# A change to a kernel

A Trainium2 kernel in Tile for eight cores. Each change is traced through the code before it is run; then its result is given, and at the end why.

## The inputs

From the reference program:

~~~python
D_MODEL = 2048
BATCH = 1
SEQ = 256
DEPTH = 1
SCONV_DIM = D_MODEL // 2
CONV_K = 3
POOL_DIM = D_MODEL // 2
POOL_WINDOWS = (2, 4, 8, 16)
POOL_GROUPS = len(POOL_WINDOWS)
POOL_GROUP_DIM = POOL_DIM // POOL_GROUPS
ATT_HEADS = 8
HEAD_DIM = 128
ATT_DIM = ATT_HEADS * HEAD_DIM
MOBA_BLOCK = 256
MOBA_TOPK = 3
QUERY_CHUNK = 32
N_BRANCH = 3
IN_DIM = 3 * SCONV_DIM + POOL_DIM + 3 * ATT_DIM + N_BRANCH * D_MODEL
D_FF = 5632
RMS_EPS = 1e-6
kernel_name = 'hybrid_conv_pool_moba_macaron'
_drawn_inputs = setup_float32
def setup_float32(seed: int = 0) -> dict:
    key = jax.random.key(0)
    ks = jax.random.split(key, 20)
    f32 = jnp.float32
    def w(k, shape, fan_in):
        return jax.random.normal(k, shape, f32) * (fan_in ** -0.5)
    def gain(k, shape, noise):
        return 1.0 + noise * jax.random.normal(k, shape, f32)
    L = DEPTH
    return {
        'x': jax.random.normal(ks[0], (BATCH, SEQ, D_MODEL), f32),
        'ffn1_norm': gain(ks[1], (L, D_MODEL), 0.05),
        'ffn1_w_in': w(ks[2], (L, D_MODEL, 2 * D_FF), D_MODEL),
        'ffn1_w_out': w(ks[3], (L, D_FF, D_MODEL), D_FF),
        'mix_norm': gain(ks[4], (L, D_MODEL), 0.05),
        'mix_w_in': w(ks[5], (L, D_MODEL, IN_DIM), D_MODEL),
        'conv_w': w(ks[6], (L, CONV_K, SCONV_DIM), CONV_K),
        'conv_w_out': w(ks[7], (L, SCONV_DIM, D_MODEL), SCONV_DIM),
        'pool_w': w(ks[8], (L, POOL_GROUPS, POOL_GROUP_DIM, POOL_GROUP_DIM), POOL_GROUP_DIM),
        'pool_scale': gain(ks[9], (L, POOL_DIM), 0.1),
        'pool_w_out': w(ks[10], (L, POOL_DIM, D_MODEL), POOL_DIM),
        'attn_w_out': w(ks[11], (L, ATT_DIM, D_MODEL), ATT_DIM),
        'mix_w_out': w(ks[12], (L, D_MODEL, D_MODEL), D_MODEL),
        'ffn2_norm': gain(ks[13], (L, D_MODEL), 0.05),
        'ffn2_w_in': w(ks[14], (L, D_MODEL, 2 * D_FF), D_MODEL),
        'ffn2_w_out': w(ks[15], (L, D_FF, D_MODEL), D_FF),
        'final_norm': gain(ks[16], (D_MODEL,), 0.05),
    }
def setup_float32(seed=0):
    import zlib
    import numpy as np
    out = dict(_drawn_inputs(seed))
    spreads = {}
    factors = {'ffn2_norm': 3.404}
    for name, (base, spread) in spreads.items():
        noise = np.random.default_rng([zlib.crc32(name.encode()), seed]).standard_normal(out[name].shape)
        drawn = base * np.exp(spread * noise) if base else spread * noise
        out[name] = __import__('jax').numpy.asarray(drawn.astype(out[name].dtype))
    for name, factor in factors.items():
        out[name] = (out[name] * factor).astype(out[name].dtype)
    return out
def setup_inputs():
    return {k: jnp.asarray(v).astype(jnp.bfloat16) for k, v in setup_float32(0).items()}
~~~

## The kernel

This version passes the check below.

~~~python
import numpy as np
import ml_dtypes
import concourse.bass as bass
from concourse import mybir
from concourse.masks import make_identity
BF = mybir.dt.bfloat16
F32 = mybir.dt.float32
I32 = mybir.dt.int32
ACT = mybir.ActivationFunctionType
ALU = mybir.AluOpType
AX = mybir.AxisListType
ALL8 = ("core_a", "core_b", "hbm")
GROUPS = [list(range(8))]
EPS = 1e-6
WINDOW = 2.5
WINDOW_FIRST = 3.0
WINDOW_LAST = 2.1
WINDOW_D2 = 2.3
def input_shard_spec():
    return {
        "ffn1_w_out": (None, ALL8, None),
        "ffn2_w_out": (None, None, ALL8),
        "final_norm": (ALL8,),
        "mix_w_out": (None, ALL8, None),
        "conv_w": (None, None, ("core_a", "core_b")),
        "conv_w_out": (None, None, ALL8),
        "pool_w_out": (None, None, ALL8),
        "attn_w_out": (None, None, ALL8),
        "pool_w": (None, ("core_a", "core_b"), None, "hbm"),
        "pool_scale": (None, ALL8),
    }
def _tables():
    q = np.arange(128)
    db = (q[:, None] + 128) - np.arange(256)[None, :]
    dist = np.where(db >= 0, -db, -1e30).astype(np.float32)
    bb = np.zeros((8, 128, 640), np.float32)
    inv = np.zeros((8, 24), np.float32)
    for r in range(8):
        bb[r, :, :256] = dist
        w = (2, 4, 8, 16)[r // 2]
        cnt = np.minimum(np.arange(256) + 1, w).astype(np.float32)
        inv[r, :17] = 1.0 / cnt[:17]
        for g in range(2):
            slope = 2.0 ** -(r // 2 * 2 + g + 1)
            inv[r, 17 + g] = 128.0 ** -0.5 / slope
            inv[r, 19 + g] = slope
        inv[r, 21 + r % 2] = 1.0
        s = q[:, None]
        win = ((s <= q[None, :]) & (s > q[None, :] - w)).astype(np.float32)
        for h in range(2):
            bb[r, :, 256 + 128 * h:384 + 128 * h] = win - np.eye(128) * cnt[None, 128 * h:128 * h + 128]
        bb[r, :, 512:] = ((s - 128) > q[None, :] - w).astype(np.float32)
    bb = bb.astype(ml_dtypes.bfloat16)
    return bb, inv
def _pos(k):
    return 8 * (k % 2) + k // 2
def _tile_at(pos):
    return 2 * (pos % 8) + pos // 8
def kernel(tc, ins, outs):
    nc = tc.nc
    x = ins["x"]
    out = outs[0]
    bb_np, inv_np = _tables()
    bb_d = nc.inline_tensor(bb_np, name="bbtab")
    inv_d = nc.inline_tensor(inv_np, name="invtab")
    with (
        tc.sbuf_pool(name="wpool", bufs=1) as wp,
        tc.sbuf_pool(name="cpool", bufs=1) as cp,
        tc.sbuf_pool(name="apool", bufs=2) as ap,
        tc.sbuf_pool(name="spool", bufs=2) as sp,
        tc.psum_pool(name="psum", bufs=8) as pp,
    ):
        def bank(shape=(128, 512), dt=F32):
            return pp.tile(list(shape), dt, name="pb", tag="pb")
        xt = [wp.tile([128, 2048], BF, name="xtok%d" % h, tag=t) for h, t in enumerate(("w_pool_w_out", "w_g"))]
        vecs = cp.tile([128, 128], BF, name="vecs")
        vec0 = cp.tile([16, 128], BF, name="vec0")
        epst = cp.tile([128, 1], F32, name="epst")
        ones = cp.tile([128, 128], BF, name="ones")
        ident = cp.tile([128, 128], BF, name="ident")
        nc.vector.memset(ones[:], 1.0 / 2048)
        nc.vector.memset(epst[:], EPS)
        nc.vector.memset(vecs[:], 0.0)
        make_identity(nc, ident[:])
        for h in range(2):
            if h == 1:
                nc.sync.dma_start(out=vec0[:], in_=ins["ffn1_norm"][0, :].rearrange("(t p) -> t p", p=128))
            for j in range(2):
                (nc.sync, nc.scalar)[j].dma_start(out=xt[h][:, j * 1024:(j + 1) * 1024], in_=x[0, h * 128:(h + 1) * 128, j * 1024:(j + 1) * 1024])
        pid = nc.sync.partition_id()
        for i, n in enumerate(("mix_norm", "ffn2_norm")):
            nc.gpsimd.dma_start(out=vecs[16 * i:16 * i + 16, :], in_=ins[n][0, :].rearrange("(t p) -> t p", p=128))
        for g in range(2):
            nc.gpsimd.dma_start(out=vecs[64 + 3 * g:67 + 3 * g, :], in_=ins["conv_w"][0, :, 128 * g:128 * g + 128])
        nc.gpsimd.dma_start(out=vecs[70:71, :], in_=ins["pool_scale"][:, :])
        wq = []
        window = [WINDOW_FIRST]
        def wdma(out, in_, us):
            d = nc.sync.dma_start(out=out, in_=in_)
            flight = 0.0
            for p, c in reversed(wq):
                flight += c
                if flight > window[0]:
                    tc.add_manual_dep(d.ins, p.ins.name, mybir.DependencyInfo(mybir.DependencyClass.Sync, mybir.DependencyReason.DATA), reason="bounded prefetch")
                    break
            wq.append((d, us))
        def load_u(name, n):
            w = ins[name]
            wu = wp.tile([128, 16, 1408], BF, name="wu", tag="wu")
            def piece(k0, k1, c0, c1, s):
                wdma(wu[:, k0:k1, 704 * s + c0:704 * s + c1],
                     w[0, 128 * k0:128 * k1, bass.ds(pid * 704 + 5632 * s + c0, c1 - c0)].rearrange("(k p) c -> p k c", p=128),
                     (k1 - k0) * (c1 - c0) / 1290)
            for kk in range(0, 16, n):
                if n == 2 and kk == 8:
                    window[0] = WINDOW_LAST
                for k in (0, 2) if n == 4 and kk == 0 else (kk,):
                    m = 2 if kk == 0 else n
                    piece(k, k + m, 0, 384, 0)
                    piece(k, k + m, 0, 320, 1)
            for kk in range(0, 16, n):
                piece(kk, kk + n, 384, 704, 0)
            for kk in range(0, 16, n):
                piece(kk, kk + n, 320, 704, 1)
            return wu
        wd = wp.tile([128, 6, 2048], BF, name="wd", tag="wd")
        nc.vector.memset(wd[0:64, 5, :], 0.0)
        def load_d(name):
            w, d = ins[name], wd
            for j in range(4):
                c = slice(512 * j, 512 * j + 512)
                for k0, k1 in ((0, 2), (2, 4), (4, 5)):
                    wdma(d[:, k0:k1, c], w[0, 64 + 128 * k0:64 + 128 * k1, c].rearrange("(k p) c -> p k c", p=128), 0.4 * (k1 - k0))
                wdma(d[64:128, 5, c], w[0, 0:64, c], 0.2)
        wu = load_u("ffn1_w_in", 4)
        load_d("ffn1_w_out")
        window[0] = WINDOW
        mw = ins["mix_w_in"]
        def load_p(tile_ap, col, n=4):
            for k in range(0, 16, n):
                wdma(tile_ap[:, k:k + n, :], mw[0, 128 * k:128 * (k + n), bass.ds(col, 256)].rearrange("(k p) c -> p k c", p=128), 0.2 * n)
        w_r = [wp.tile([128, 16, 256], BF, name="w_r%d" % i) for i in range(3)]
        w_p = wp.tile([128, 16, 256], BF, name="w_p")
        pair = pid // 2
        role = pid % 2
        w_pw = wp.tile([128, 2, 128], BF, name="w_pw")
        load_p(w_r[0], role * 4096 + pair * 256, 4)
        xo = ap.tile([32, 2048], BF, name="xo", tag="send")
        wdma(xo[0:16, :], x[0, bass.ds(pid * 16, 16), :], 0.2)
        wdma(xo[16:32, :], x[0, bass.ds(pid * 16 + 128, 16), :], 0.2)
        load_p(w_r[1], role * 4096 + pair * 256 + 1024, 2)
        load_p(w_r[2], role * 4096 + pair * 256 + 2048, 2)
        load_p(w_p, pair * 256 + 3072, 2)
        wdma(w_pw[:], ins["pool_w"][0, 0, :, :].rearrange("(k p) c -> p k c", p=128), 0.36)
        bb = cp.tile([128, 640], BF, name="bb")
        wdma(bb[:], bb_d[bass.ds(pid, 1), :, :].rearrange("o p f -> (o p) f"), 0.5)
        inv = cp.tile([128, 24], F32, name="inv")
        wdma(inv[:], inv_d[bass.ds(pid, 1), :].to_broadcast([128, 24]), 0.1)
        w_g, w_bo, w_mo = [], [], []
        def load_d2():
            t = wp.tile([128, 44, 256], BF, name="wd2", tag="wd")
            w = ins["ffn2_w_out"][0].rearrange("(r q) c -> q r c", q=704)
            def tail():
                for r in range(8):
                    wdma(t[16 * r:16 * r + 16, 40:44, :], ins["ffn2_w_out"][0, 704 * r:704 * r + 64, :].rearrange("(c p) f -> p c f", p=16), 0.1)
            for k in range(5):
                if k == 2:
                    tail()
                dst = t[:, 0:16, :].rearrange("p (r k) c -> p r k c", k=2)[:, :, k, :] if k < 2 else t[:, 16:40, :].rearrange("p (r k) c -> p r k c", k=3)[:, :, k - 2, :]
                for r in range(0, 8, 2):
                    wdma(dst[:, r:r + 2, :], w[64 + 128 * k:192 + 128 * k, r:r + 2, :], 0.4)
            return t
        def load_gates():
            g = wp.tile([128, 3, 16, 256], BF, name="wg", tag="w_g")
            for i in range(3):
                w_g.append(g[:, i])
                load_p(w_g[i], pid * 256 + 7168 + 2048 * i)
            for n in ("conv_w_out", "pool_w_out", "attn_w_out"):
                t = wp.tile([128, 8, 256], BF, name="wo_" + n, tag="w_" + n)
                for k in range(0, 8, 4):
                    wdma(t[:, k:k + 4, :], ins[n][0, 128 * k:128 * k + 512, :].rearrange("(k p) c -> p k c", p=128), 0.8)
                w_bo.append(t)
        def load_mo():
            t = wp.tile([128, 2, 2048], BF, name="wmo", tag="w_mo")
            for k in range(2):
                for j in range(2):
                    c = slice(1024 * j, 1024 * j + 1024)
                    wdma(t[:, k, c], ins["mix_w_out"][0, 128 * k:128 * k + 128, c], 0.8)
            w_mo.append(t)
        actT = []
        for h in range(2):
            t = cp.tile([128, 6, 128], BF, name="act%d" % h)
            nc.vector.memset(t[0:64, 5, :], 0.0)
            actT.append(t)
        gv = cp.tile([128, 128], F32, name="gv")
        g0 = cp.tile([128, 16], F32, name="g0")
        G = [g0[:], gv[:, 0:16], gv[:, 16:32]]
        hx = [wp.tile([128, 16, 128], BF, name="hx%d" % h, tag=t) for h, t in enumerate(("w_conv_w_out", "w_attn_w_out"))]
        def load_gains():
            p = bank((128, 128), BF)
            nc.tensor.transpose(p[:], vecs[:], ident[:])
            nc.vector.tensor_copy(gv[:, 0:32].rearrange("p (i b a) -> p i b a", b=2, a=8), p[:, 0:32].rearrange("p (i a b) -> p i b a", b=2, a=8))
            nc.vector.tensor_copy(gv[:, 64:71], p[:, 64:71])
        warm = cp.tile([128, 1], F32, name="warm")
        def sqrt_table():
            nc.scalar.activation(warm[:], epst[:], ACT.Sqrt)
        def warm_up():
            sqrt_table()
            p = bank((128, 128))
            for i in range(25):
                nc.tensor.matmul(p[:], ones[:], ones[:], start=True, stop=True)
        def first_gain():
            p = bank((128, 16), BF)
            nc.tensor.transpose(p[:], vec0[:], ident[0:16, 0:16])
            nc.vector.tensor_copy(g0[:], p[:])
        def x_stats(h):
            junk = ap.tile([128, 2048], BF, name="junk", tag="send")
            ssq = sp.tile([128, 2], F32, name="ssq")
            for j in range(2):
                c = slice(1024 * j, 1024 * j + 1024)
                nc.scalar.activation(junk[:, c], xt[h][:, c], ACT.Square, accum_out=ssq[:, j:j + 1])
            return ssq
        def x_rstd(ssq, name):
            ms = sp.tile([128, 1], F32, name="ms")
            nc.vector.tensor_reduce(out=ms[:], in_=ssq[:], op=ALU.add, axis=AX.X)
            nc.scalar.activation(ms[:], ms[:], ACT.Sqrt, bias=epst[:], scale=1.0 / 2048)
            rs = sp.tile([128, 1], F32, name="rs")
            nc.vector.reciprocal(rs[:], ms[:])
            nc.vector.tensor_scalar(out=rs[:], in0=rs[:], scalar1=2048.0, scalar2=None, op0=ALU.mult)
            dg = sp.tile([128, 2, 128], BF, name=name, bufs=1)
            nc.vector.tensor_scalar(out=dg[:, 0, :], in0=ident[:], scalar1=rs[:], scalar2=None, op0=ALU.mult)
            nc.vector.scalar_tensor_tensor(out=dg[:, 1, :], in0=ident[:], scalar=rs[:], in1=dg[:, 0, :], op0=ALU.mult, op1=ALU.subtract)
            return dg
        def x_spread(bc, h, dg):
            p = bank((128, 128))
            for j in range(2):
                nc.tensor.matmul(p[:], ones[:], dg[:, j, :], start=j == 0, stop=j == 1)
            nc.vector.tensor_copy(bc[:, h, :], p[:])
        def xpose(h):
            pts = [bank((128, 8, 128), BF) for j in range(2)]
            for kk in range(16):
                nc.tensor.transpose(pts[kk // 8][:, kk % 8, :], xt[h][:, kk * 128:kk * 128 + 128], ident[:])
            return pts
        def x_evict(h, pts, q):
            j, k0 = q // 2, q % 2 * 4
            nc.vector.tensor_tensor(out=hx[h][:, 4 * q:4 * q + 4, :], in0=pts[j][:, k0:k0 + 4, :], in1=G[0][:, 4 * q:4 * q + 4].unsqueeze(2).to_broadcast([128, 4, 128]), op=ALU.mult)
        res = [cp.tile([128, 16, 16], F32, name="res%d" % h) for h in range(2)]
        def load_res():
            po = bank((128, 16, 32), BF)
            for k in range(16):
                nc.tensor.transpose(po[:, _pos(k), :], xo[:, k * 128:k * 128 + 128], ident[0:32, 0:32])
            for h in range(2):
                nc.vector.tensor_copy(res[h][:], po[:, :, 16 * h:16 * h + 16])
        def hk_x(ht):
            return lambda k: ht[:, k, :]
        def hk_g(ht):
            return lambda k: ht[:, :, _pos(k), :]
        def mm_up(wu, ps, cols, hk, ks):
            for i, c in enumerate(cols):
                for k in ks:
                    nc.tensor.matmul(ps[:, i, :], wu[:, k, c:c + 128], hk(k), start=k == 0 and i == 0, stop=k == 15 and i == len(cols) - 1)
        CA0 = (0, 128, 256)
        CB0 = (768, 896)
        CA1 = (384, 512, 640)
        CB1 = (1024, 1152, 1280)
        def glu0(h, sil, pa, pb, after=None):
            nc.scalar.activation(sil[0:64, 0:3, :], pa[64:128, 0:3, :], ACT.Silu)
            nc.scalar.activation(sil[64:128, 0:2, :], pa[0:64, 1:3, :], ACT.Silu)
            nc.scalar.activation(sil[64:128, 5, :], pa[0:64, 0, :], ACT.Silu)
            if after is not None:
                after()
            nc.vector.tensor_tensor(out=actT[h][:, 0:2, :], in0=sil[:, 0:2, :], in1=pb[:, 0:2, :], op=ALU.mult)
        def scaled(bch, t, n):
            nc.vector.tensor_tensor(out=t, in0=t, in1=bch.unsqueeze(1).to_broadcast([128, n, 128]), op=ALU.mult)
        def first_up0(wu, hks, bc, between):
            sils = [new_sil() for h in range(2)]
            pas = [bank((128, 4, 128)) for h in range(2)]
            pbs = [bank((128, 4, 128)) for h in range(2)]
            for k0, k1 in ((0, 2), (2, 4), (4, 8), (8, 12), (12, 16)):
                for cols, banks in ((CA0, pas), (CB0, pbs)):
                    for h in range(2):
                        mm_up(wu, banks[h], cols, hks[h], range(k0, k1))
                if k1 == 12:
                    between()
            for h in range(2):
                scaled(bc[:, h, :], pas[h][:, 0:3, :], 3)
                glu0(h, sils[h], pas[h], pbs[h], lambda: scaled(bc[:, h, :], sils[h][:, 0:2, :], 2))
            return sils
        def first_up1a(wu, hk, h, sil, bch):
            pa = bank((128, 4, 128))
            mm_up(wu, pa, CA1, hk, range(16))
            scaled(bch, pa[:, 0:3, :], 3)
            nc.scalar.activation(sil[0:64, 3:5, :], pa[64:128, 0:2, :], ACT.Silu)
            nc.scalar.activation(sil[64:128, 2:5, :], pa[0:64, 0:3, :], ACT.Silu)
            nc.vector.tensor_tensor(out=actT[h][64:128, 5, :], in0=sil[64:128, 5, :], in1=pa[64:128, 2, :], op=ALU.mult)
            scaled(bch, sil[:, 2:5, :], 3)
        def first_up1b(wu, hk, h, sil):
            pb = bank((128, 4, 128))
            mm_up(wu, pb, CB1, hk, range(16))
            nc.vector.tensor_tensor(out=actT[h][:, 2:5, :], in0=sil[:, 2:5, :], in1=pb[:, 0:3, :], op=ALU.mult)
        def new_sil():
            return sp.tile([128, 6, 128], BF, name="sil", tag="sil")
        def up0(wu, hks, order, between=None, after=None):
            sils = {h: new_sil() for h in hks}
            pas = {h: bank((128, 4, 128)) for h in hks}
            pbs = {h: bank((128, 4, 128)) for h in hks}
            for h, k0, k1 in order:
                if h < 0:
                    between()
                    continue
                ks = range(k0, k1)
                mm_up(wu, pas[h], CA0, hks[h], ks)
                mm_up(wu, pbs[h], CB0, hks[h], ks)
            for h in hks:
                glu0(h, sils[h], pas[h], pbs[h], after)
            return sils
        def up1(wu, hk, h, sil, mid=None, part=None, early=None):
            pa, k0 = part or (bank((128, 4, 128)), 0)
            if early is not None:
                mm_up(wu, pa, CA1, hk, range(k0, 9))
                early()
                k0 = 9
            mm_up(wu, pa, CA1, hk, range(k0, 16))
            nc.scalar.activation(sil[0:64, 3:5, :], pa[64:128, 0:2, :], ACT.Silu)
            nc.scalar.activation(sil[64:128, 2:5, :], pa[0:64, 0:3, :], ACT.Silu)
            if part is not None:
                sqrt_table()
            if mid is not None:
                mid()
            nc.vector.tensor_tensor(out=actT[h][64:128, 5, :], in0=sil[64:128, 5, :], in1=pa[64:128, 2, :], op=ALU.mult)
            pb = bank((128, 4, 128))
            mm_up(wu, pb, CB1, hk, range(16))
            nc.vector.tensor_tensor(out=actT[h][:, 2:5, :], in0=sil[:, 2:5, :], in1=pb[:, 0:3, :], op=ALU.mult)
        def down(w, nk, rhs, engs="bbbb", mid=None):
            snd = ap.tile([128, 8, 16, 16], BF, name="snd", tag="send")
            for n in range(4):
                if mid is not None and n in mid:
                    mid[n]()
                ps = bank((128, 4, 128))
                kg = ((0, 1, 5), (2, 3, 4)) if nk == 6 else (range(nk),)
                last = kg[-1][-1]
                for ks in kg:
                    if mid is not None and ks[0] == 2 and (n, 1) in mid:
                        mid[n, 1]()
                    for c in range(4):
                        ct = 4 * n + 2 * (c % 2) + c // 2
                        for k in ks:
                            nc.tensor.matmul(ps[:, c, :], w[:, k, ct * 128:ct * 128 + 128], rhs(k), start=k == 0 and c == 0, stop=k == last and c == 3)
                for b in range(2):
                    dst = snd[:, :, 8 * b + 2 * n:8 * b + 2 * n + 2, :].rearrange("p s c t -> p c s t")
                    src = ps[:, 2 * b:2 * b + 2, :].rearrange("p c (s t) -> p c s t", t=16)
                    if engs[n] == "a" or (engs[n] == "b" and b == 0):
                        nc.scalar.copy(dst, src)
                    else:
                        nc.vector.tensor_copy(dst, src)
            return snd
        def down_halves(w, rhs, at, mid):
            snd = ap.tile([128, 8, 16, 16], BF, name="snd", tag="send")
            pss = [bank((128, 4, 128)) for n in range(4)]
            for i, ks in enumerate(((0, 1, 5), (2, 3, 4))):
                for n in range(4):
                    if (i, n) == (0, at):
                        mid()
                    for c in range(4):
                        ct = 4 * n + 2 * (c % 2) + c // 2
                        for k in ks:
                            nc.tensor.matmul(pss[n][:, c, :], w[:, k, ct * 128:ct * 128 + 128], rhs(k), start=k == 0 and c == 0, stop=k == 4 and c == 3)
                    if i == 1:
                        for b in range(2):
                            dst, src = snd[:, :, 8 * b + 2 * n:8 * b + 2 * n + 2, :].rearrange("p s c t -> p c s t"), pss[n][:, 2 * b:2 * b + 2, :].rearrange("p c (s t) -> p c s t", t=16)
                            if n == 3 and b == 1:
                                nc.vector.tensor_copy(dst, src)
                            else:
                                nc.scalar.copy(dst, src)
            return snd
        def reduce_scatter(cc, snd, rcv):
            sem = cc.free.pop(0)
            n = cc.remote_dma_broadcast_einops(rcv[:], snd[:].rearrange("p s c t -> p s (c t)"), remote_sem=sem, rearrange="R p S f -> S p R f")
            cc.wait_inc(sem, n, acquire=[rcv[:]])
            return rcv
        def all_gather(cc, src, rcv):
            sem = cc.free.pop(0)
            n = cc.remote_dma_broadcast_einops(rcv[:], src, remote_sem=sem, repeat="R p f -> S p R f")
            cc.wait_inc(sem, n, acquire=[rcv[:]])
            return rcv
        def exchange(outs_, sems, stream):
            return tc.collective(replica_groups=GROUPS, shared_outs=[t[:] for t in outs_], sems=sems, stream=stream)
        def rsqrt(ps, w):
            v = sp.tile([128, w], F32, name="nv")
            nc.vector.tensor_scalar(out=v[:], in0=ps[:], scalar1=EPS, scalar2=None, op0=ALU.add)
            i = sp.tile([128, w], I32, name="ni")
            nc.vector.tensor_scalar(out=i[:], in0=v[:].bitcast(I32), scalar1=1, scalar2=None, op0=ALU.logical_shift_right)
            nc.vector.tensor_scalar(out=i[:], in0=i[:], scalar1=-1.0, scalar2=float(0x5F3759DF), op0=ALU.mult, op1=ALU.add)
            y = i[:].bitcast(F32)
            for n in range(2):
                t = sp.tile([128, w], F32, name="nt%d" % n)
                y2 = sp.tile([128, w], F32, name="ny%d" % n)
                nc.vector.tensor_tensor(out=t[:], in0=y, in1=y, op=ALU.mult)
                nc.vector.scalar_tensor_tensor(out=t[:], in0=t[:], scalar=-0.5, in1=v[:], op0=ALU.mult, op1=ALU.mult)
                nc.vector.scalar_tensor_tensor(out=y2[:], in0=t[:], scalar=1.5, in1=y, op0=ALU.add, op1=ALU.mult)
                y = y2[:]
            return y2
        def fold1(rcv, h, scale, g):
            fold1a(rcv)
            return fold1b(rcv, h, scale, g)
        def fold1a(rcv):
            nc.vector.tensor_tensor(out=rcv[:, 0:4, :], in0=rcv[:, 0:4, :], in1=rcv[:, 4:8, :], op=ALU.add)
            nc.vector.tensor_tensor(out=rcv[:, 0:2, :], in0=rcv[:, 0:2, :], in1=rcv[:, 2:4, :], op=ALU.add)
        def fold1b(rcv, h, scale, g):
            r2 = res[h][:].rearrange("p c t -> p (c t)")
            for j in range(2):
                nc.vector.scalar_tensor_tensor(out=r2, in0=rcv[:, j, :], scalar=scale, in1=r2, op0=ALU.mult, op1=ALU.add)
            sq = sp.tile([128, 16, 16], BF, name="sq", bufs=1)
            nc.scalar.activation(sq[:], res[h][:], ACT.Square)
            gx = sp.tile([128, 16, 16], F32, name="gx", bufs=1)
            nc.vector.tensor_tensor(out=gx[:], in0=res[h][:], in1=g.unsqueeze(2).to_broadcast([128, 16, 16]), op=ALU.mult)
            return sq, gx
        def fold2(sqgx, fast=False):
            sq, gx = sqgx
            pq = bank((128, 16, 16))
            nc.tensor.matmul(pq[:], ones[:], sq[:], start=True, stop=True)
            ps = sp.tile([128, 16], F32, name="ssq16", bufs=1)
            nc.vector.tensor_reduce(out=ps[:], in_=pq[:].rearrange("p c t -> p t c"), op=ALU.add, axis=AX.X)
            if fast:
                rt = sp.tile([128, 16], F32, name="rt16")
                nc.scalar.activation(rt[:], ps[:], ACT.Sqrt, bias=epst[:])
                rstd = sp.tile([128, 16], F32, name="rr16")
                nc.vector.reciprocal(rstd[:], rt[:])
            else:
                rstd = rsqrt(ps, 16)
            hs = sp.tile([128, 16, 16], BF, name="hs", bufs=1)
            nc.vector.tensor_tensor(out=hs[:], in0=gx[:], in1=rstd[:].unsqueeze(1).to_broadcast([128, 16, 16]), op=ALU.mult)
            return hs
        def gather_h(cc, hs, ht):
            all_gather(cc, hs[:].rearrange("p c t -> p (c t)"), ht)
            return ht[:].rearrange("p r (c t) -> p r c t", t=16)
        bands = bb[:, 256:512]
        band_prev = bb[:, 512:640]
        kT = cp.tile([128, 2, 256], BF, name="kT")
        vt = cp.tile([128, 2, 2, 128], BF, name="vt")
        pt = cp.tile([128, 2, 256], BF, name="pt")
        ut = cp.tile([128, 2, 258], F32, name="ut")
        nc.vector.memset(ut[:, :, 0:2], 0.0)
        pscale = gv[:, 70:71]
        is_conv, is_att = inv[:, 21:22], inv[:, 22:23]
        def mm16(ps, w, c0, hk):
            for k in range(16):
                nc.tensor.matmul(ps, w[:, k, c0:c0 + 128], hk(k), start=k == 0, stop=k == 15)
        class Mix:
            def __init__(self, h, ht):
                self.h = h
                self.hk = hk_g(ht)
                self.tok = slice(128 * h, 128 * h + 128)
                self.br = sp.tile([128, 3, 128], BF, name="br", tag="brs")
                self.kw = 128 * (h + 1)
            def proj(self, w, mid=None):
                ps = bank((128, 2, 128))
                for c in range(2):
                    if c == 1 and mid is not None:
                        mid()
                    mm16(ps[:, c, :], w, 128 * c, self.hk)
                return ps
            def q(self, mid=None):
                self.p0 = self.proj(w_r[0], mid)
                self.qT = sp.tile([128, 2, 128], BF, name="qT", bufs=1)
                nc.scalar.copy(self.qT[:], self.p0[:])
            def k(self, mid=None):
                self.p1 = self.proj(w_r[1], mid)
                nc.scalar.copy(kT[:, :, self.tok], self.p1[:])
            def vx(self, after=None):
                self.p2 = self.proj(w_r[2])
                if after is not None:
                    self.pps = bank((128, 2, 128))
                    for k in range(16):
                        if k == 6:
                            after()
                        nc.tensor.matmul(self.pps[:, 0, :], w_p[:, k, 0:128], self.hk(k), start=k == 0, stop=k == 15)
                acs = sp.tile([128, 2, 128], F32, name="acs", tag="cv", bufs=1)
                nc.scalar.activation(acs[:], self.p1[:], ACT.Copy, scale=is_conv)
                self.vs = sp.tile([128, 2, 128], BF, name="vs", bufs=1)
                nc.scalar.activation(self.vs[:], self.p2[:], ACT.Copy, scale=is_att)
                o = 128 * self.h
                nc.vector.tensor_tensor(out=ut[:, :, o + 2:o + 130], in0=acs[:], in1=self.p2[:], op=ALU.mult)
            def pp(self, started=False):
                if started:
                    ps = self.pps
                    mm16(ps[:, 1, :], w_p, 128, self.hk)
                else:
                    ps = self.proj(w_p)
                self.ps_ = sp.tile([128, 2, 128], BF, name="pps", bufs=1)
                nc.scalar.copy(self.ps_[:], ps[:])
            def scores(self):
                kw, h = self.kw, self.h
                pS = bank((128, 2, 256))
                for g in range(2):
                    nc.tensor.matmul(pS[:, g, 0:kw], self.qT[:, g, :], kT[:, g, 0:kw], start=True, stop=True)
                dist = bb[:, 128:256] if h == 0 else bb[:, 0:256]
                s = sp.tile([128, 2, 256], F32, name="sc", bufs=1)
                mx = sp.tile([128, 2], F32, name="mx")
                self.den = sp.tile([128, 2], F32, name="den")
                self.P = sp.tile([128, 2, 256], BF, name="P", bufs=1)
                for g in range(2):
                    nc.vector.scalar_tensor_tensor(out=s[:, g, 0:kw], in0=pS[:, g, 0:kw], scalar=inv[:, 17 + g:18 + g], in1=dist, op0=ALU.mult, op1=ALU.add)
                nc.vector.tensor_reduce(out=mx[:], in_=s[:, :, 0:kw], op=ALU.max, axis=AX.X, negate=True)
                nc.vector.tensor_tensor(out=mx[:], in0=mx[:], in1=inv[:, 19:21], op=ALU.mult)
                for g in range(2):
                    nc.scalar.activation(self.P[:, g, 0:kw], s[:, g, 0:kw], ACT.Exp, bias=mx[:, g:g + 1], scale=inv[:, 19 + g:20 + g], accum_out=self.den[:, g:g + 1])
            def softmax(self):
                kw = self.kw
                nc.vector.reciprocal(self.den[:], self.den[:])
                for g in range(2):
                    nc.vector.tensor_scalar(out=self.P[:, g, 0:kw], in0=self.P[:, g, 0:kw], scalar1=self.den[:, g:g + 1], scalar2=None, op0=ALU.mult)
            def vp_t(self):
                ps = bank((128, 4, 128), BF)
                for c in range(2):
                    nc.tensor.transpose(ps[:, c, :], self.vs[:, c, :], ident[:])
                for c in range(2):
                    nc.tensor.transpose(ps[:, 2 + c, :], self.ps_[:, c, :], ident[:])
                nc.scalar.copy(vt[:, self.h, :, :], ps[:, 0:2, :])
                nc.scalar.copy(pt[:, self.h, :], ps[:, 2:4, :].rearrange("p c t -> p (c t)"))
            def conv(self):
                o = 128 * self.h
                cv = sp.tile([128, 2, 128], F32, name="cv", bufs=1)
                for g in range(2):
                    cw = gv[:, 64 + 3 * g:67 + 3 * g]
                    if self.h == 0:
                        nc.vector.tensor_scalar(out=cv[:, g, :], in0=ut[:, g, o:o + 128], scalar1=cw[:, 0:1], scalar2=None, op0=ALU.mult)
                    else:
                        nc.scalar.activation(cv[:, g, :], ut[:, g, o:o + 128], ACT.Copy, scale=cw[:, 0:1])
                    for t in (1, 2):
                        nc.vector.scalar_tensor_tensor(out=cv[:, g, :], in0=ut[:, g, o + t:o + t + 128], scalar=cw[:, t:t + 1], in1=cv[:, g, :], op0=ALU.mult, op1=ALU.add)
                nc.vector.tensor_tensor(out=cv[:], in0=cv[:], in1=self.p0[:], op=ALU.mult)
                self.cv = cv
            def p_t(self):
                h = self.h
                pT = bank((128, 2, 2, 128), BF)
                for g in range(2):
                    for j in range(h + 1):
                        nc.tensor.transpose(pT[:, g, j, :], self.P[:, g, 128 * j:128 * j + 128], ident[:])
                self.PT = sp.tile([128, 2, 2, 128], BF, name="PT", bufs=1)
                nc.vector.tensor_copy(self.PT[:, :, 0:h + 1, :], pT[:, :, 0:h + 1, :])
            def pool_band(self):
                h = self.h
                pD = bank((128, 2, 128))
                for c in range(2):
                    cs = slice(128 * c, 128 * c + 128)
                    nc.tensor.matmul(pD[:, c, :], pt[:, h, cs], bands[:, self.tok], start=True, stop=h == 0)
                    if h == 1:
                        nc.tensor.matmul(pD[:, c, :], pt[:, 0, cs], band_prev, start=False, stop=True)
                self.dT = sp.tile([128, 2, 128], BF, name="dT", tag="qT", bufs=1)
                n = 16 if h == 0 else 0
                nc.vector.tensor_scalar(out=self.dT[:, :, n:], in0=pD[:, :, n:], scalar1=inv[:, 16:17], scalar2=None, op0=ALU.mult)
                if n:
                    nc.vector.tensor_tensor(out=self.dT[:, :, 0:n], in0=pD[:, :, 0:n], in1=inv[:, 0:n].unsqueeze(1).to_broadcast([128, 2, n]), op=ALU.mult)
            def pv(self):
                h = self.h
                pO = bank((128, 2, 128))
                for g in range(2):
                    for j in range(h + 1):
                        nc.tensor.matmul(pO[:, g, :], vt[:, j, g, :], self.PT[:, g, j, :], start=j == 0, stop=j == h)
                nc.vector.tensor_tensor(out=self.br[:, 0:2, :], in0=self.cv[:], in1=pO[:], op=ALU.add)
            def pool_out(self):
                pY = bank((128, 128))
                for c in range(2):
                    nc.tensor.matmul(pY[:], w_pw[:, c, :], self.dT[:, c, :], start=c == 0, stop=c == 1)
                nc.scalar.activation(self.br[:, 2, :], pY[:], ACT.Copy, scale=pscale)
            def gather(self, cc, bra):
                all_gather(cc, self.br[:].rearrange("p b t -> p (b t)"), bra)
                self.bra = bra[:].rearrange("p r (b t) -> p r b t", t=128)
            def gate_init(self):
                self.gt = sp.tile([128, 3, 2, 128], BF, name="gt", tag="sil")
            def gate(self, i, mid=None, at=(1, 0)):
                ps = bank((128, 2, 128))
                for c in range(2):
                    for k in range(16):
                        if mid is not None and (c, k) == at:
                            mid()
                        nc.tensor.matmul(ps[:, c, :], w_g[i][:, k, c * 128:c * 128 + 128], self.hk(k), start=k == 0, stop=k == 15)
                return ps
            def gate_part(self, i, ps, ks):
                for c in range(2):
                    for k in ks:
                        nc.tensor.matmul(ps[:, c, :], w_g[i][:, k, c * 128:c * 128 + 128], self.hk(k), start=c == 0 and k == 0, stop=c == 1 and k == 15)
            def gate_act(self, i, ps):
                nc.scalar.activation(self.gt[:, i, :, :], ps[:], ACT.Tanh, scale=0.5)
            def branch(self, i, split=False):
                banks = [bank((128, 2, 128)) for c in range(2 if split else 1)]
                if i == 0:
                    self.tmp = [sp.tile([128, 2, 128], F32, name="tmp%d" % j, bufs=1) for j in range(2)]
                    self.mg = sp.tile([128, 2, 128], BF, name="mg", bufs=1)
                dst = self.tmp[0] if i == 0 else self.tmp[1]
                o = self.tmp[0] if i == 1 else self.mg
                def combine(c, ps):
                    nc.vector.scalar_tensor_tensor(out=dst[:, c, :], in0=self.gt[:, i, c, :], scalar=1.0, in1=ps[:, c, :], op0=ALU.add, op1=ALU.mult)
                    if i > 0:
                        nc.vector.tensor_tensor(out=o[:, c, :], in0=self.tmp[0][:, c, :], in1=self.tmp[1][:, c, :], op=ALU.add)
                for c in range(2):
                    for k in range(8):
                        r, b = ((k // 2 * 2, k % 2), (k, 2), (k // 2 * 2 + 1, k % 2))[i]
                        nc.tensor.matmul(banks[c % len(banks)][:, c, :], w_bo[i][:, k, c * 128:c * 128 + 128], self.bra[:, r, b, :], start=k == 0, stop=k == 7)
                    if split:
                        combine(slice(c, c + 1), banks[c])
                if not split:
                    combine(slice(0, 2), banks[0])
            def out(self, engs="bbbb", mid=None):
                return down(w_mo[0], 2, lambda k: self.mg[:, k, :], engs, mid)
            def out_k(self, engs="aava"):
                snd = ap.tile([128, 8, 16, 16], BF, name="snd", tag="send")
                pss = [bank((128, 4, 128)) for j in range(4)]
                for k in range(2):
                    for j in range(4):
                        for c in range(4):
                            ct = _tile_at(4 * j + c)
                            nc.tensor.matmul(pss[j][:, c, :], w_mo[0][:, k, ct * 128:ct * 128 + 128], self.mg[:, k, :], start=k == 0 and c == 0, stop=k == 1 and c == 3)
                        if k == 1:
                            dst = snd[:, :, 4 * j:4 * j + 4, :].rearrange("p s c t -> p c s t")
                            src = pss[j][:].rearrange("p c (s t) -> p c s t", t=16)
                            if engs[j] == "a":
                                nc.scalar.copy(dst, src)
                            else:
                                nc.vector.tensor_copy(dst, src)
                return snd
        def load_final():
            gn = sp.tile([128, 256], BF, name="gn", tag="P", bufs=1)
            nc.sync.dma_start(out=gn[:], in_=ins["final_norm"][:].unsqueeze(0).to_broadcast([128, 256]))
            return gn
        def push(cc, dst, src, pattern="R p f -> S p R f", **kw):
            sem = cc.free.pop(0)
            n = cc.remote_dma_broadcast_einops(dst, src, remote_sem=sem, repeat=pattern, **kw)
            cc.wait_inc(sem, n, acquire=[dst])
        def share_res(cc, h, dst):
            r = res[h][:].rearrange("p (b s) t -> p b s t", b=2)
            hl = ap.tile([128, 4, 8, 16], BF, name="hl", tag="send")
            nc.vector.tensor_scalar(out=hl[:, 0:2], in0=r, scalar1=2.0, scalar2=None, op0=ALU.mult)
            nc.vector.scalar_tensor_tensor(out=hl[:, 2:4], in0=r, scalar=2.0, in1=hl[:, 0:2], op0=ALU.mult, op1=ALU.subtract)
            sem = cc.free.pop(0)
            n = cc.remote_dma_broadcast_einops(dst, hl[:], remote_sem=sem, rearrange="R p a S t -> S p a R t")
            cc.wait_inc(sem, n, acquire=[dst])
        def share_lo(cc, h, dst):
            push(cc, dst[:, 0:16, :].rearrange("p (r k) t -> p r k t", k=2), actT[h][:, 0:2, :], "R p k t -> S p R k t")
        def share_hi(cc, h, dst):
            push(cc, dst[:, 40:44, :], actT[h][64:128, 5, :], "R (c p) t -> S (R p) c t", sizes={"c": 4, "p": 16})
            push(cc, dst[:, 16:40, :].rearrange("p (r k) t -> p r k t", k=3), actT[h][:, 2:5, :], "R p k t -> S p R k t")
        def down_cols(cc, w, acts, resg, ot, ssg, gn, before=None):
            zg = sp.tile([128, 256], BF, name="zg", tag="hs", bufs=1)
            jz = sp.tile([128, 256], BF, name="jz", tag="sq", bufs=1)
            ss = sp.tile([128, 2], F32, name="ssz")
            parts = [(0, 192), (192, 256)]
            pss = [bank((128, c1 - c0)) for c0, c1 in parts]
            for u in range(4):
                b = u % 2
                lhs = resg[:, u].rearrange("p r t -> p (r t)")
                if b == 0:
                    nc.tensor.matmul(pss[0][:, 0:128], lhs, ident[:], start=u == 0, stop=False)
                else:
                    nc.tensor.matmul(pss[0][:, 128:192], lhs, ident[:, 0:64], start=False, stop=False)
                    nc.tensor.matmul(pss[1][:], lhs, ident[:, 64:128], start=u == 1, stop=False)
            order = [*range(16), *range(40, 44), *range(16, 40)]
            if before is not None:
                before()
            for b, (c0, c1) in enumerate(parts):
                for k in order:
                    nc.tensor.matmul(pss[b][:], acts[:, k, :], w[:, k, c0:c1], start=False, stop=k == 39)
                nc.scalar.activation(jz[:, c0:c1], pss[b][:], ACT.Square, scale=0.5, accum_out=ss[:, b:b + 1])
                nc.vector.scalar_tensor_tensor(out=zg[:, c0:c1], in0=pss[b][:], scalar=0.5, in1=gn[:, c0:c1], op0=ALU.mult, op1=ALU.mult)
                if b == 1:
                    push(cc, ssg, ss[:])
                push(cc, ot[:, :, c0:c1], zg[:, c0:c1])
            return ssg
        def finish_rows(h, ot, ssg):
            ms = sp.tile([128, 1], F32, name="ms")
            nc.vector.tensor_reduce(out=ms[:], in_=ssg.rearrange("p r b -> p (r b)"), op=ALU.add, axis=AX.X)
            rt = sp.tile([128, 1], F32, name="rt")
            nc.scalar.activation(rt[:], ms[:], ACT.Sqrt, bias=epst[:], scale=1.0 / 2048)
            rstd = sp.tile([128, 1], F32, name="rr")
            nc.vector.reciprocal(rstd[:], rt[:])
            for j, (r0, r1) in enumerate(((0, 2), (2, 5), (5, 8))):
                src = ot[:, r0:r1].rearrange("p r f -> p (r f)")
                if j == 2:
                    nc.scalar.activation(src, src, ACT.Copy, scale=rstd[:])
                else:
                    nc.vector.tensor_scalar(out=src, in0=src, scalar1=rstd[:], scalar2=None, op0=ALU.mult)
                (nc.sync, nc.sync, nc.scalar)[j].dma_start(out=out[0, 128 * h:128 * h + 128, 256 * r0:256 * r1], in_=src)
        eng = mybir.EngineType
        with tc.manual_schedule(engines={eng.PE, eng.DVE, eng.Activation}):
            def act(h):
                return lambda k: actT[h][:, k, :]
            ONE = lambda h: [(h, 0, 16)]
            box = {}
            def early(key, fn):
                def run():
                    box[key] = fn()
                return run
            rcv1 = [ap.tile([128, 8, 256], BF, name="rcvA", tag="rcv", bufs=1), wp.tile([128, 8, 256], BF, name="rcvB", tag="w_mo")]
            hb1 = [ap.tile([128, 8, 256], BF, name="hg%d" % h, tag="h") for h in range(2)]
            bra = [ap.tile([128, 8, 384], BF, name="bra%d" % h, tag="br") for h in range(2)]
            with exchange([*rcv1, *hb1, bra[0]], 5, "first") as cc:
                cc.free = list(cc.sems)
                fx = [hk_x(hx[0]), hk_x(hx[1])]
                warm_up()
                ssq0 = x_stats(0)
                pts0 = xpose(0)
                first_gain()
                x_evict(0, pts0, 0)
                ssq1 = x_stats(1)
                pts1 = xpose(1)
                x_evict(1, pts1, 0)
                x_evict(0, pts0, 1)
                x_evict(1, pts1, 1)
                x_evict(0, pts0, 2)
                x_evict(1, pts1, 2)
                dg = [x_rstd(ssq0, "vs"), x_rstd(ssq1, "pps")]
                x_evict(0, pts0, 3)
                x_evict(1, pts1, 3)
                bc = sp.tile([128, 2, 128], F32, name="tmp0", bufs=1)
                def spread():
                    for h, q in enumerate(dg):
                        x_spread(bc, h, q)
                sils = first_up0(wu, fx, bc, spread)
                first_up1a(wu, fx[0], 0, sils[0], bc[:, 0, :])
                first_up1a(wu, fx[1], 1, sils[1], bc[:, 1, :])
                sqrt_table()
                first_up1b(wu, fx[0], 0, sils[0])
                ra = reduce_scatter(cc, down(wd, 6, act(0)), rcv1[0])
                load_gains()
                pb1 = bank((128, 4, 128))
                mm_up(wu, pb1, CB1, fx[1], range(11))
                load_res()
                mm_up(wu, pb1, CB1, fx[1], range(11, 16))
                f = fold1(ra, 0, 0.5, G[1])
                nc.vector.tensor_tensor(out=actT[1][:, 2:5, :], in0=sils[1][:, 2:5, :], in1=pb1[:, 0:3, :], op=ALU.mult)
                snd = down_halves(wd, act(1), 3, early("h", lambda: gather_h(cc, fold2(f, True), hb1[0])))
                h0 = box["h"]
                rb = reduce_scatter(cc, snd, rcv1[1])
                load_gates()
                A = Mix(0, h0)
                A.q()
                A.k()
                f = fold1(rb, 1, 0.5, G[1])
                load_mo()
                wu2 = load_u("ffn2_w_in", 2)
                f1 = f
                A.vx(early("h", lambda: gather_h(cc, fold2(f1, True), hb1[1])))
                A.pp(True)
                h1 = box["h"]
                A.scores()
                A.gate_init()
                A.gate_act(0, A.gate(0))
                A.vp_t()
                A.conv()
                A.softmax()
                pg1 = bank((128, 2, 128))
                A.gate_part(1, pg1, range(4))
                A.pool_band()
                B = Mix(1, h1)
                B.q()
                A.p_t()
                def heads_a():
                    A.pool_out()
                    A.pv()
                B.k(heads_a)
                A.gather(cc, bra[0])
                B.vx()
                A.gate_part(1, pg1, range(4, 16))
                A.gate_act(1, pg1)
                B.conv()
                A.gate_act(2, A.gate(2))
                B.scores()
                A.branch(0)
                A.branch(1)
                A.branch(2)
                B.softmax()
                B.pp()
            late = [wp.tile([128, 2, 2048], BF, name="late%d" % i, tag=t) for i, t in enumerate(("w_r0", "w_r1", "w_r2", "w_p"))]
            rcvA2 = ap.tile([128, 8, 256], BF, name="rcvA2", tag="rcv", bufs=1)
            rcv2 = [rcvA2[:], late[0][:, 0, :].rearrange("p (r f) -> p r f", r=8)]
            hb2 = [late[i][:, 1, :].rearrange("p (r f) -> p r f", r=8) for i in range(2)]
            with tc.collective(replica_groups=GROUPS, shared_outs=[bra[1][:], *rcv2, *hb2], sems=5, stream="second") as cc:
                cc.free = list(cc.sems)
                ra = reduce_scatter(cc, A.out(mid={2: B.vp_t}), rcv2[0])
                B.p_t()
                B.gate_init()
                B.pool_band()
                def pooled():
                    B.pv()
                    B.pool_out()
                    B.gather(cc, bra[1])
                B.gate_act(0, B.gate(0, pooled))
                g1 = B.gate(1)
                sqrt_table()
                f = fold1(ra, 0, 0.5, G[2])
                g2 = B.gate(2, early("h", lambda: gather_h(cc, fold2(f, True), hb2[0])), (0, 14))
                B.gate_act(1, g1)
                B.gate_act(2, g2)
                h0 = box["h"]
                B.branch(0)
                B.branch(1)
                B.branch(2, True)
                gn = load_final()
                window[0] = WINDOW_D2
                wd2 = load_d2()
                hk = hk_g(h0)
                def fold_b():
                    sqrt_table()
                    box["f"] = fold1(box["rb"], 1, 0.5, G[2])
                sils = up0(wu2, {0: hk}, [(0, 0, 2), (-1, 0, 0), (0, 2, 16)], early("rb", lambda: reduce_scatter(cc, B.out_k(), rcv2[1])), fold_b)
                up1(wu2, hk, 0, sils[0], early=early("h", lambda: gather_h(cc, fold2(box["f"], True), hb2[1])))
                h1 = box["h"]
            actg = wp.tile([128, 2, 44, 128], BF, name="actg", tag="w_g")
            actg = [actg[:, h] for h in range(2)]
            ots = [t.rearrange("p (r f) -> p r f", r=8) for t in (late[2][:, 0, :], late[2][:, 1, :])]
            resg = [late[3][:, 1, 512 * h:512 * h + 512].rearrange("p (a r t) -> p a r t", a=4, r=8) for h in range(2)]
            ssg = [late[3][:, 1, 1024 + 32 * h:1056 + 32 * h].bitcast(F32).rearrange("p (r b) -> p r b", b=2) for h in range(2)]
            with tc.collective(replica_groups=GROUPS, shared_outs=[*actg, *resg, *ots, *ssg], sems=15, stream="third") as cc:
                cc.free = list(cc.sems)
                share_lo(cc, 0, actg[0])
                share_hi(cc, 0, actg[0])
                for h in range(2):
                    share_res(cc, h, resg[h])
                hk = hk_g(h1)
                sils = up0(wu2, {1: hk}, ONE(1))
                share_lo(cc, 1, actg[1])
                up1(wu2, hk, 1, sils[1])
                share_hi(cc, 1, actg[1])
                sqrt_table()
                down_cols(cc, wd2, actg[0], resg[0], ots[0], ssg[0], gn)
                down_cols(cc, wd2, actg[1], resg[1], ots[1], ssg[1], gn, lambda: finish_rows(0, ots[0], ssg[0]))
                finish_rows(1, ots[1], ssg[1])
~~~

## The check

Each version is built for the chip and then run in the instruction-level simulator with its race detector on. The run must end, and the outputs must be finite and agree with the reference within bounds. A version can fail by a data race, a semaphore race, a deadlock, NaN or inf, wrong values, a read of memory that it has not written, or a refusal by the build. The simulator fills memory that was never written with NaN and refuses most reads of bytes that still belong to an earlier tile. Tile gives a tile its slot at its first write; tiles of one tag take their slots in the order in which the code first writes them, while other ready work may be reordered; a deadlock over slots is found when the kernel is built. The race detector takes semaphore waits and drains, with what follows from them, as order. Queue order serves between TensorE's matmuls and transposes, except in the row-tile case below; on another engine it does not order a compute instruction's write after an earlier compute instruction's read, whatever the distance. It also counts as data races, when nothing orders them, two engines on one PSUM bank and 32-partition quadrant, reads included; two matmuls from different row tiles of one tiling mode into one bank and quadrant; and two Pool instructions in which different Q7 cores both read or both write the same 16 partitions, the cores being counted from each operand's start partition. A wait on an engine's compute instruction covers its earlier compute instructions. Most reads of SBUF or PSUM bytes last written under another tensor's name are refused, padding included.

## Change 1, to the kernel above

~~~diff
--- before.py
+++ after.py
@@ -547,7 +547,7 @@
                     nc.tensor.matmul(pD[:, c, :], pt[:, h, cs], bands[:, self.tok], start=True, stop=h == 0)
                     if h == 1:
                         nc.tensor.matmul(pD[:, c, :], pt[:, 0, cs], band_prev, start=False, stop=True)
-                self.dT = sp.tile([128, 2, 128], BF, name="dT", tag="qT", bufs=1)
+                self.dT = sp.tile([128, 2, 128], BF, name="dT", bufs=1)
                 n = 16 if h == 0 else 0
                 nc.vector.tensor_scalar(out=self.dT[:, :, n:], in0=pD[:, :, n:], scalar1=inv[:, 16:17], scalar2=None, op0=ALU.mult)
                 if n:
@@ -751,9 +751,9 @@
                 A.softmax()
                 pg1 = bank((128, 2, 128))
                 A.gate_part(1, pg1, range(4))
-                A.pool_band()
                 B = Mix(1, h1)
                 B.q()
+                A.pool_band()
                 A.p_t()
                 def heads_a():
                     A.pool_out()
@@ -803,7 +803,7 @@
                 def fold_b():
                     sqrt_table()
                     box["f"] = fold1(box["rb"], 1, 0.5, G[2])
-                sils = up0(wu2, {0: hk}, [(0, 0, 2), (-1, 0, 0), (0, 2, 16)], early("rb", lambda: reduce_scatter(cc, B.out_k(), rcv2[1])), fold_b)
+                sils = up0(wu2, {0: hk}, [(0, 0, 3), (-1, 0, 0), (0, 3, 16)], early("rb", lambda: reduce_scatter(cc, B.out_k(), rcv2[1])), fold_b)
                 up1(wu2, hk, 0, sils[0], early=early("h", lambda: gather_h(cc, fold2(box["f"], True), hb2[1])))
                 h1 = box["h"]
             actg = wp.tile([128, 2, 44, 128], BF, name="actg", tag="w_g")
~~~

### Trace

1. Hunks in order.
- `pool_band`: `dT` drops `tag="qT"`. It becomes a tag of its own with `bufs=1`, [128, 2, 128] BF, 512 bytes per partition in spool. Tag qT now holds only `qT`.
- First collective: `A.pool_band()` moves from before `B = Mix(1, h1)` to after `B.q()`.
- Second collective: the split of `up0` around `between` moves from k=2 to k=3. This touches wu2 rows k=2, the two banks pa/pb, and the place of `B.out_k`.

2. Does the extra slot fit? Growth is 512 bytes, but SBUF is nearly full, so it is added up per partition, with slots rounded to 32 bytes.
- wpool: w_pool_w_out 4096, w_g 24576, wu 45056, wd 24576, three w_r 24576, w_p 8192, w_pw 512, w_conv_w_out 4096, w_attn_w_out 4096, w_mo 8192; sum 147968.
- cpool: vecs, vec0, ones, ident 1024; epst and warm 64; bb 1280; inv 96; act 3072; gv 512; g0 64; res 2048; kT, vt, pt 3072; ut 2080; sum 13312.
- apool: send 8192, rcv 4096, h 8192, br 12288; sum 32768.
- spool: ssq, ms, rs 192; vs and pps 1024; sil 3072; sq 512; gx 1024; ssq16 64; rt16 and rr16 256; hs 512; brs 1536; qT 512; cv 1024; mx and den 128; P 1024; sc 2048; PT 1024; tmp0 and tmp1 2048; mg 512; ssz, rt, rr 192; dT 512; sum 17216. The `rsqrt` tiles never appear, since every `fold2` call passes True.
- Total 211264. The Trainium skill's SBUF page gives about 208 KiB usable. That leaves about 1,500 bytes, so it fits on the printed allocations; any hidden scratch of the collective is not printed.

3. Could tag qT deadlock or be overwritten early? First writes are now A.qT, then B.qT. A.qT is read by the `pS` matmuls in `A.scores()`, which precede `B.q()` on PE. Its release depends on nothing later, so B's `nc.scalar.copy(self.qT[:], ...)` can proceed.

4. Tag dT: A.dT is written by `A.pool_band()` and read by `A.pool_out()` in `heads_a`, inside `B.k(heads_a)`, which comes after. B.dT is written in the second collective's `B.pool_band()`, long after those matmuls. For h=0, `[:, :, 16:]` and `[:, :, 0:16]` together cover all columns; for h=1, `n=0` covers them in one write. No byte is read unwritten or under another name.

5. Does the moved `pool_band` still meet its inputs? It reads `pt[:, 0]`, copied in `A.vp_t()` before, and `bands`. `B.vp_t`, which of `pt` writes only `pt[:, 1]`, comes much later. The band matmuls now queue on PE behind `B.q()`, which waits for h1. That gather was issued inside `A.vx` through `fold2(f1, True)`, whose inputs precede it, so neither h1 nor its senders wait on `pool_band`. No cycle forms.

6. PSUM slots, numbering pg1 as j: B.p0 j+1, pD j+2, pT j+3, B.p1 j+4, pY j+5, pO j+6, B.p2 j+7. These are eight tiles, and the pool has eight slots. Bank j+8 is `A.gate(2)`, after `A.gate_act(1, pg1)` frees pg1. Bank j+9 is `B.scores`, after `B.conv()` does its last read of p0. If slots simply rotate, j+10 (`A.branch(0)`) takes pD, drained by the DVE dT ops well before. `B.conv` needs only results of code that stands before it, among them those of `A.vx`, `B.q` and `B.vx`, so every wait points backward.

7. Is pg1's open accumulation harmed by the reorder? `gate_part` starts only at `c==0 and k==0`; B.q and pD live in other banks, so no `first_mm` there clears its bits. In pD, each column half completes (`start=True, stop=h == 0`) before the next starts. Intact.

8. `up0` order: k=0..2, `between`, k=3..15. Together that is 0 to 15 once each; `start` falls at k=0 and `stop` at k=15. `B.out_k` takes four other banks. With pa, pb and the two split `branch(2)` banks the total is eight, the same set of first writes in the same order as before, and the branch banks drain by `combine` on DVE beforehand.

9. Does k=2 now wait on something that `out_k` must release? Rows 2 and 3 arrive in the kk=2 pieces of `load_u("ffn2_w_in", 2)`. They are queued on sync after `load_mo` and before gn and wd2. Slot wu was freed by the first FFN, and the prefetch-window waits name earlier DMAs only. `hk(2)` reads h0 (`_pos(2)`=1), whole since the gather. No dependence on B's exchange; only a delay.

10. Weighing: the tightest place is space, about 1,500 bytes spare after the addition. The riskiest new access is A.dT's write after `B.q()`; its read in `A.pool_out()` inside `B.k(heads_a)` still follows it, with its own slot. The matmul order over k and all values are unchanged. The forecast is a pass, with unseen scratch the residual risk.

Verdict before the run: it passes the check (chance of passing: 91 in 100).

### Result

The version passed the check.

## Why change 1 passed

A near version deadlocked:

~~~text
concourse.bass_interp.DeadlockException: Deadlock detected!
Tile late1_1606 (needed by I-1611, InstRemoteDMABroadcastHostgenTriggerAnt from kernel.py::778) is waiting for a slot of tag 'w_r1' of pool 'wpool' (bufs=1); all of that tag's slots are held by w_r1_173.
Tile dT_1338 (needed by I-1339, InstTensorScalarPtr from kernel.py::552) is waiting for a slot of tag 'qT' of pool 'spool' (bufs=1); all of that tag's slots are held by qT_1333.
If the tiles on a line above must be live at the same time, raise bufs= for their tag or give some of them another tag.
[cut]
~~~

From that version to this one:

~~~diff
--- before.py
+++ after.py
@@ -548,5 +548,5 @@
                     if h == 1:
                         nc.tensor.matmul(pD[:, c, :], pt[:, 0, cs], band_prev, start=False, stop=True)
-                self.dT = sp.tile([128, 2, 128], BF, name="dT", tag="qT", bufs=1)
+                self.dT = sp.tile([128, 2, 128], BF, name="dT", bufs=1)
                 n = 16 if h == 0 else 0
                 nc.vector.tensor_scalar(out=self.dT[:, :, n:], in0=pD[:, :, n:], scalar1=inv[:, 16:17], scalar2=None, op0=ALU.mult)
~~~

The break could come at the reorder in `A.pool_band()` and `B.q()`. With `B.q()` first, tag `qT` is written as A.qT then B.qT; if `dT` shared that single slot, A.dT would come third and need B.qT released.

B.qT is last read by the `pS` matmuls in `B.scores()`. On PE these stand after `B.k(heads_a)`, whose `A.pool_out()` reads `self.dT`. So A.dT waits for B.qT, B.qT for `B.scores()`, `B.scores()` for `A.pool_out()`, and that for A.dT: a ring.

`self.dT = sp.tile([128, 2, 128], BF, name="dT", bufs=1)` gives `dT` its own slot and cuts the ring. The near version differs only there. Its message has dT_1338 waiting on tag `qT` held by qT_1333, likely B's. The line about late1_1606 is likely a result: the second half of `B.k`, which reads `w_r[1]`, never runs.

The old order, A.qT, A.dT, B.qT, B.dT, was safe with the shared tag: A.dT's last reader, `A.pool_out()`, comes after `B.q()` in the code but stands on PE ahead of `B.scores()`, the reader of B.qT, so the write of B.qT could wait for it. The rule, one slot per `bufs=1` tag taken in code order of first writes, comes from the code and the stated check, and the message confirms it.

On a chip. No chip run of this version is shown, and a pass in the simulator leaves that open.

The trace in hindsight. The forecast was right. Steps 3 and 4 decided it: A.qT is released by `A.scores()` before B.qT needs the slot, and A.dT has a slot of its own. Step 3 stopped short of saying that the shared tag would have closed a ring through `B.scores()` and `A.pool_out()`; the near run supplies that.

The sums recount: 147968 + 13312 + 32768 + 17216 = 211264, which leaves about 1,500 bytes under the usable space of about 208 KiB. Step 2 rested on the printed allocations only, and step 6 on a guess that slots rotate. The passing build settles that the version fits and that its slot waits form no cycle.

To carry over. When an allocation is moved past another of the same `bufs=1` tag, list the first writes in the new order and check that each holder's last reader does not stand, on its engine, behind a reader of the tile that waits.
